# A change to a kernel

A Trainium2 kernel in raw Bass. Each change is traced through the code before it is run; then its result is given, and at the end why.

## The inputs

From the reference program:

~~~python
D_MODEL = 1024
BATCH = 1
SEQ = 256
DEPTH = 1
N_BRANCH = 4
BRANCH_W = D_MODEL // 4
POOL_WINDOWS = (2, 4, 8, 16)
POOL_GROUPS = len(POOL_WINDOWS)
POOL_GW = BRANCH_W // POOL_GROUPS
SG_HEADS = 4
SG_CHUNK = 128
SG_HD = BRANCH_W // SG_HEADS
CONV_WIDTH = 31
ATT_HEADS = 4
ATT_HD = BRANCH_W // ATT_HEADS
ATT_BLOCK = 128
COL_SIZES = (
    BRANCH_W,
    2 * BRANCH_W,
    2 * BRANCH_W,
    BRANCH_W,
    BRANCH_W,
    BRANCH_W,
    ATT_HEADS,
    N_BRANCH * D_MODEL,
)
COL_TOTAL = int(sum(COL_SIZES))
COL_SPLITS = tuple(int(i) for i in np.cumsum(COL_SIZES)[:-1])
N_EXPERTS = 64
TOP_K = 6
N_GROUPS = 8
TOPK_GROUPS = 4
EXPERT_FF = 256
SHARED_FF = 256
ROUTE_SCALE = 2.5
MOE_CHUNK = 128
EPS = 1e-6
N_MOD = 6
kernel_name = "hybrid_pool_sgmlp_conformer_fox_moe_adaln"
_drawn_inputs = setup_inputs
def setup_inputs(seed: int = 0) -> dict:
    key = jax.random.key(seed)
    ks = jax.random.split(key, 32)
    f32 = jnp.float32
    n = lambda i, shape: jax.random.normal(ks[i], shape, dtype=f32)
    L, D, E = DEPTH, D_MODEL, N_EXPERTS
    return {
        "x": n(0, (BATCH, SEQ, D)),
        "c": n(1, (BATCH, D)),
        "w_in": n(2, (L, D, COL_TOTAL)) * D ** -0.5,
        "b_f": 3.0 + 0.5 * n(3, (L, ATT_HEADS)),
        "pool_w": n(4, (L, POOL_GROUPS, POOL_GW, POOL_GW)) * POOL_GW ** -0.5,
        "pool_scale": 1.0 + 0.1 * n(5, (L, BRANCH_W)),
        "sg_ln_g": 1.0 + 0.1 * n(6, (L, BRANCH_W)),
        "sg_ln_b": 0.02 * n(7, (L, BRANCH_W)),
        "sg_w": n(8, (L, SG_HEADS, SG_CHUNK, SG_CHUNK)) * (0.5 * SG_CHUNK ** -0.5),
        "sg_b": 1.0 + 0.1 * n(9, (L, SG_HEADS, SG_CHUNK)),
        "conv_w": n(10, (L, CONV_WIDTH, BRANCH_W)) * CONV_WIDTH ** -0.5,
        "conv_b": 0.02 * n(11, (L, BRANCH_W)),
        "conv_ln_g": 1.0 + 0.1 * n(12, (L, BRANCH_W)),
        "conv_ln_b": 0.02 * n(13, (L, BRANCH_W)),
        "w_branch": n(14, (L, N_BRANCH, BRANCH_W, D)) * BRANCH_W ** -0.5,
        "w_out": n(15, (L, D, D)) * D ** -0.5,
        "mix_norm_g": 1.0 + 0.1 * n(16, (L, D)),
        "ffn_norm_g": 1.0 + 0.1 * n(17, (L, D)),
        "ada_w": n(18, (L, D, N_MOD * D)) * (0.5 * D ** -0.5),
        "ada_b": 0.02 * n(19, (L, N_MOD * D)),
        "router_w": n(20, (L, D, E)) * D ** -0.5,
        "router_bias": 0.01 * n(21, (L, E)),
        "exp_w1": n(22, (L, E, D, EXPERT_FF)) * D ** -0.5,
        "exp_w3": n(23, (L, E, D, EXPERT_FF)) * D ** -0.5,
        "exp_w2": n(24, (L, E, EXPERT_FF, D)) * EXPERT_FF ** -0.5,
        "shared_w1": n(25, (L, D, SHARED_FF)) * D ** -0.5,
        "shared_w3": n(26, (L, D, SHARED_FF)) * D ** -0.5,
        "shared_w2": n(27, (L, SHARED_FF, D)) * SHARED_FF ** -0.5,
        "final_norm_g": 1.0 + 0.1 * n(28, (D,)),
    }
def setup_inputs(seed=0):
    import zlib
    import numpy as np
    out = dict(_drawn_inputs(seed))
    spreads = {}
    factors = {'sg_ln_g': 3.095, 'sg_ln_b': 26.535, 'conv_b': 3.527, 'conv_ln_b': 3.761}
    for name, (base, spread) in spreads.items():
        noise = np.random.default_rng([zlib.crc32(name.encode()), seed]).standard_normal(out[name].shape)
        drawn = base * np.exp(spread * noise) if base else spread * noise
        out[name] = __import__('jax').numpy.asarray(drawn.astype(out[name].dtype))
    for name, factor in factors.items():
        out[name] = (out[name] * factor).astype(out[name].dtype)
    return out
~~~

## The kernel

This version passes the check below. Parts that the changes do not touch are left out, as marked.

~~~python
from contextlib import ExitStack
import concourse.bass as bass
from concourse import mybir
F32 = mybir.dt.float32
I32 = mybir.dt.int32
F32R = mybir.dt.float32r
ALU = mybir.AluOpType
ACT = mybir.ActivationFunctionType
AX = mybir.AxisListType.X
P = 128
D = 1024
T = 256
TB = T // P
KD = D // P
# ... lines 15 to 25 left out
CAP = 32
PAIRS = E // 2
MAX_PASS = P // CAP
# ... lines 29 to 32 left out
RING_PAIRS = 2
SLOTS = 6 * RING_PAIRS
STEPS = PAIRS // RING_PAIRS
GROUP = 4
BODY_PAIRS = 2 * GROUP
BODIES = PAIRS // BODY_PAIRS
BODY_STEPS = BODY_PAIRS // RING_PAIRS
SPLIT = BODIES // 2
SPARE_PAIR = BODY_PAIRS - 1
SPAN = GROUP * P
UNIT = 2048
LOW, HIGH = slice(0, UNIT // 2), slice(UNIT // 2, UNIT)
MIX = ["conv_g", "conv_a", "q", "k", "v", "sg_v", "sg_u", "pool"]
FIRST_READS = 6
# ... lines 47 to 68 left out
C_AT, C_W = {}, 0
# ... lines 70 to 75 left out
P_AT, P_W = {}, 0
# ... lines 77 to 85 left out
def decoder_layer(nc, a, out):
    with ExitStack() as ctx:
# ... lines 88 to 91 left out
        def carver(region, size):
            at = [0]
# ... lines 94 to 190 left out
        y_part = [sb(f"y_part{i}", [P, D], F32R) for i in range(2)]
        take = sb("take", [P, 2, GROUP, TB, 2 * CAP], F32R)
        give = sb("give", [P, 2, P], F32R)
        gate_parts = sb("gate_parts", [P, TB, 2, E], F32R)
        turner = sb("turner", [P, 2, P + 8], F32R)
# ... lines 196 to 201 stand in the diff
            return xg[:, k // 2, k % 2 * GROUP + m, :] if parity else xg[:, m, k % 2 * GROUP + k // 2, :]
        def gathered_row(parity, k):
            return xg[:, k // 2, k % 2 * GROUP:(k % 2 + 1) * GROUP, :] if parity else xg[:, :, k % 2 * GROUP + k // 2, :]
# ... lines 205 to 221 left out
        bank = [ctx.enter_context(nc.psum_tensor(f"bank{i}", [P, 512], F32)) for i in range(8)]
        B_UNIT = [0, 1]
        B_UNIT_0 = [0, 4]
# ... lines 225 to 232 stand in the diff
        w13_landed = [sem(f"w13_landed{r}") for r in range(RING_PAIRS)]
        w13_low = [sem(f"w13_low{r}") for r in range(RING_PAIRS)]
        w13_half = sem("w13_half")
        w2_last = sem("w2_last")
        spare_landed = sem("spare_landed")
        w2_landed = [sem(f"w2_landed{r}") for r in range(RING_PAIRS)]
        w13_used = [sem(f"w13_used{r}") for r in range(RING_PAIRS)]
        w2_used = [sem(f"w2_used{r}") for r in range(RING_PAIRS)]
        names = """x_in const_in par_in misc_in late_in bias_in v_step a_step p_step
# ... lines 242 to 250 left out
            take_built pair_gates gate_mm slot_gated gathered gath_read first_read sig1_done th_done hid_done turn_done turn_read
            sw2_gated x2_top give_read y0_done y_gated y_top y_low y_high pos_next sum_done x3_sq x3_var x3_rstd last_scaled last_done fin_done stored""".split()
        S = {n: sem(n) for n in names}
        unit_read = [sem(f"unit_read{b}") for b in range(2)]
        def cn(name, lo=0, hi=None):
            at = C_AT[name]
            return const[:, at + lo:at + (CONST[name] if hi is None else hi)]
        def pr(name, lo=0, hi=None):
            at = P_AT[name]
            return par[:, at + lo:at + (PARAM[name] if hi is None else hi)]
# ... lines 261 to 298 left out
        def _(sp):
            sp.dma_start(x_sb[:, :, :], a["x"][0].rearrange("(b p) d -> p b d", p=P)).then_inc(S["x_in"], 16)
            for u in UNITS:
                if u in BEFORE:
                    sp.wait_ge(*used_up(BEFORE[u]))
# ... lines 304 to 307 left out
                sp.dma_start(dst, src).then_inc(landed[SLOT[u]], 16)
            def load_13(r, e, w, it, cols=slice(0, UNIT)):
                sp.dma_start(ring[:, 6 * r + 2 * e + w, cols],
                             w13_src[w][bass.ds(it * (2 * RING_PAIRS) + (2 * r + e), 1), :, cols].rearrange("e p n -> (e p) n"))\
                  .then_inc(w13_low[r] if cols == LOW else w13_landed[r], 16)
            def load_2(r, e, it):
                sp.dma_start(ring[:, 6 * r + 4 + e, :],
                             w2_src[bass.ds(it * (2 * RING_PAIRS) + (2 * r + e), 1)].rearrange("e p n -> (e p) n"))\
                  .then_inc(w2_landed[r], 16)
            def load_pair(r, use, it, halves, first_e=0):
                if isinstance(use, int) and halves and use == 1:
                    sp.wait_ge(w13_half, 1)
                else:
                    sp.wait_ge(w13_used[r], use)
                for cols in ((LOW, HIGH) if halves else (slice(0, UNIT),)):
                    if isinstance(use, int) and use == 1 and cols == HIGH:
                        load_spare_half(1)
                        sp.wait_ge(w13_used[r], use)
                    for e in range(first_e, 2):
                        for w in range(first_e if cols == HIGH else 0, 2):
                            load_13(r, e, w, it, cols)
                sp.wait_ge(w2_used[r], use)
                for e in range(first_e, 2):
                    load_2(r, e, it)
            def load_body(body, of):
                for j in range(BODY_STEPS):
                    for r in range(RING_PAIRS):
                        load_pair(r, body * BODY_STEPS + j, of * BODY_STEPS + j, 2 * j + r >= BODY_PAIRS - 2)
            def load_spare_half(j):
                sp.wait_ge(*[(S["picked_done"], TB), (S["pair_gates"], 1)][j])
                sp.dma_start(spare_half[j], w2_src[2 * SPARE_PAIR][:, j * D:(j + 1) * D]).then_inc(spare_landed, 16)
            for r in range(RING_PAIRS):
                for e in range(2):
                    for w in range(2):
                        sp.wait_ge(*used_up(LAST[6 * r + 2 * e + w]))
                        load_13(r, e, w, 0)
                if r:
                    sp.wait_ge(S["acc_done"], N_GATE)
                    sp.wait_ge(S["x2_done"], 4)
                    sp.wait_ge(S["x2_sq"], 4)
                    for w in range(2):
                        sp.dma_start(spare[:, w, :], w13_src[w][2 * SPARE_PAIR]).then_inc(spare_landed, 16)
                    sp.wait_ge(S["h2_done"], TB)
                    sp.dma_start(scale_f, w13_src[0][2 * SPARE_PAIR + 1][:, HIGH]).then_inc(spare_landed, 16)
                    load_spare_half(0)
                for e in range(2):
                    sp.wait_ge(*used_up(LAST[6 * r + 4 + e]))
                    load_2(r, e, 0)
            for step in range(1, BODY_STEPS):
                for r in range(RING_PAIRS):
                    n = 2 * step + r
                    load_pair(r, step, step, n in (2, SPARE_PAIR - 1, SPARE_PAIR), 1 if n == SPARE_PAIR else 0)
            sp.wait_ge(S["npass_done"], 1)
            more = sp.value_load(n_more[0:1, 0:1], min_val=0, max_val=MAX_PASS - 1)
# ... lines 362 to 381 stand in the diff
                                 w2_src[E - 2 + e].rearrange("p (j d) -> p j d", j=2)[:, :, hf * 512:(hf + 1) * 512])\
                      .then_inc(w2_last if hf else w2_landed[1], 16)
            sp.wait_ge(w13_used[0], more * STEPS + STEPS)
            sp.dma_start(final_g, a["final_norm_g"].rearrange("(o d) -> o d", o=1).partition_broadcast(P)).then_inc(S["final_in"], 16)
            for k in range(4):
                sp.wait_ge(*[(S["fin_done"], k + 1), (S["last_done"], 1)][k == 3])
                tb, hf = 1 - k // 2, k % 2
                sp.dma_start(out[0, tb * P:(tb + 1) * P, hf * 512:(hf + 1) * 512],
                             h2[:, tb, hf * 512:(hf + 1) * 512]).then_inc(S["stored"], 16)
            sp.wait_ge(S["stored"], 64)
# ... lines 392 to 429 left out
        def _(act):
# ... lines 431 to 438 left out
            act.activation(ssq[:, 2:4], ssq[:, 0:2], ACT.Copy, scale=1.0 / D).then_inc(S["x_sq"], 1)
            act.wait_ge(S["x_var"], 1)
            act.activation(rstd[:, 2:4], rstd[:, 0:2], ACT.Sqrt).then_inc(S["x_rstd"], 1)
            for i in range(4):
                act.wait_ge(S["ada_done"], 2 * i + 2)
                act.activation(part[:, i, :], bank[i][:, :], ACT.Copy).then_inc(S["ada_read"], 1)
# ... lines 445 to 459 left out
            act.activation(f_tiles[:, :], bank[7][:, 0:T], ACT.Copy).then_inc(S["f_tiled"], 1)
# ... lines 461 to 489 left out
            def probs_turned(h):
                act.wait_ge(S["pT_done"], h + 1)
                act.activation(prob[:, h, :], bank[4 + h][:, 0:384], ACT.Copy).then_inc(S["pT_read"], 1)
# ... lines 493 to 523 left out
            act.activation(y[:, 3, :, :].rearrange("p j t -> p (j t)"), bank[4][:, :], ACT.Copy).then_inc(S["av_y"], 1)
# ... lines 525 to 533 left out
            for tb in range(TB):
                act.wait_ge(S["prod_done"], 4 * NB + tb + 1)
                for q in range(2):
                    act.activation(merged_T[:, tb, 4 * q:4 * q + 4, :], bank[2 * tb + q][:, :].rearrange("p (k t) -> p k t", k=4), ACT.Copy)\
                       .then_inc(S["mt_read"], 1)
            def square_2(k):
                cols = slice((k % 2) * 512, (k % 2 + 1) * 512)
                act.wait_ge(S["x2_done"], k + 1)
                act.activation(sig[:, k % 2, :], x_sb[:, k // 2, cols], ACT.Square, scale=1.0 / 32, accum_out=ssq[:, 4 + k:5 + k])\
# ... lines 543 to 546 left out
            def h2_turned(tb):
                for q in range(2):
                    act.wait_ge(S["h2T_done"], 2 * tb + q + 1)
                    act.activation(hT[:, 4 * q:4 * q + 4, tb * P:(tb + 1) * P],
                                   bank[OUT_BANK[2 * tb + q]][:, :].rearrange("p (k t) -> p k t", k=4), ACT.Copy)\
                       .then_inc(S["h2T_read"], 1)
            def leading(tb):
                act.activation(h_part[0][:, tb, :, :], h2[:, tb, :].rearrange("p (q k) -> p k q", k=KD), ACT.Copy)\
                   .then_inc(S["part_done"], 1)
            def score_halves(tb):
                act.wait_ge(S["sc_half"], tb + 1)
                act.activation(sc_T[:, tb, 0:P], bank[B_SCORE[tb]][:, 0:P], ACT.Copy).then_inc(S["sc_read"], 1)
# ... lines 559 to 578 left out
            shared_sigmoid(0)
            shared_sigmoid(1)
            for k in (0, 2, 4, 5, 6, 7):
# ... lines 582 to 592 stand in the diff
                   .then_inc(S["turn_read"], 1)
            def leading_y(n, room, y_at):
                for hf in range(2):
# ... lines 596 to 602 stand in the diff
                    def copy_gathered(q):
                        act.wait_ge(S["gathered"], 2 * n + (KD + 1 + q))
                        act.activation(gathered_row(1 - m // GROUP, 2 * (m % GROUP) + q),
                                       bank[B_GATH][:, :].rearrange("p (m s) -> p m s", m=GROUP), ACT.Copy)\
                           .then_inc(S["gath_read"], 1)
                    gated_hidden(n, r, step, B_HID, B_Y[0])
                    if gathers:
                        copy_gathered(0)
                    turned_hidden(n, r, B_HID)
# ... lines 612 to 625 stand in the diff
            act.wait_ge(S["x2_top"], 1)
            act.activation(hidT_s[:, :, :, :].rearrange("p b j t -> p (b j t)"), bank[B_GATH][:, :], ACT.Copy)\
               .then_inc(S["sh_TT"], 1)
            act.wait_ge(S["npass_done"], 1)
            more = act.value_load(n_more[0:1, 0:1], min_val=0, max_val=MAX_PASS - 1)
# ... lines 631 to 637 stand in the diff
                act.activation(h2[:, 0, hf * 512:(hf + 1) * 512], bank[B_OUT[hf]][:, :], ACT.Square, scale=1.0 / 32,
                               accum_out=ssq[:, hf:hf + 1]).then_inc(S["x3_sq"], 1)
            for tb in (1, 0):
# ... lines 641 to 643 left out
            act.activation(h2[:, 0, 512:D], bank[B_OUT[1]][:, :], ACT.Copy, scale=rstd[:, 10:11]).then_inc(S["last_scaled"], 1)
        @block.vector
        def _(dve):
# ... lines 647 to 657 left out
            for i in range(4):
                dve.wait_ge(S["col_done"], i + 1)
                at = slice(4 * (i // 2), 4 * (i // 2) + 4)
                link(dve.tensor_reduce(ada_c[:, i, :], bank[i][:, :].rearrange("p (c q r) -> p c q r", c=4, q=4)[:, :, :, 0],
                                       AX, ALU.add))
                if i % 2 == 0:
                    dve.tensor_tensor(s_c[:, at], ada_c[:, i, :], pr("shift_b")[:, at], ALU.add).then_inc(S["ac_done"], 1)
                else:
                    link(dve.tensor_tensor(ada_c[:, i, :], ada_c[:, i, :], pr("scale_b")[:, at], ALU.add))
                    dve.scalar_tensor_tensor(out=a_c[:, at], in0=ada_c[:, i, :], scalar=1.0, in1=pr("mix_g")[:, at],
# ... lines 668 to 708 left out
            def accumulate(i):
# ... lines 710 to 716 left out
                for q in range(4):
                    at = cact[:, 4 * half + q:4 * half + q + 1]
# ... lines 719 to 816 left out
            def cast_out(m):
                cols = slice((m % 2) * 512, (m % 2 + 1) * 512)
# ... lines 819 to 861 left out
            def residual_2(k):
                tb, cols = k // 2, slice((k % 2) * 512, (k % 2 + 1) * 512)
# ... lines 864 to 869 left out
                dve.tensor_tensor(x_sb[:, tb, cols], x_sb[:, tb, cols], gb[:, :], ALU.add).then_inc(S["x2_done"], 1)
# ... lines 871 to 880 left out
            def trailing(tb):
                dve.wait_ge(S["part_done"], tb + 1)
                dve.tensor_tensor(h_part[1][:, tb, :, :], h2[:, tb, :].rearrange("p (q k) -> p k q", k=KD),
                                  h_part[0][:, tb, :, :], ALU.subtract).then_inc(S["rest_done"], 1)
# ... lines 885 to 933 left out
            def build(m, first, before):
                sl = slice(first, first + 2) if isinstance(first, int) else bass.ds(first, 2)
                if not isinstance(first, int):
                    dve.wait_ge(S["pos_next"], before)
                pp = pos[:, :, sl].unsqueeze(3).to_broadcast([P, TB, 2, CAP])
                dve.tensor_tensor(take[:, m // GROUP, m % GROUP, :, :].rearrange("p t (e s) -> p t e s", e=2), iota_2, pp,
                                  ALU.is_equal).then_inc(S["take_built"], 2)
                dve.wait_ge(S["take_built"], before * 2 + 2)
                dve.tensor_scalar(pos[:, :, sl], pos[:, :, sl], -float(CAP), None, ALU.add).then_inc(S["pos_next"], 1)
            def pair_gates(r, first):
                sl = slice(first, first + 2) if isinstance(first, int) else bass.ds(first, 2)
                dve.tensor_copy(turner[:, r, P:P + 8].rearrange("p (t i e) -> p t i e", t=TB, i=2), gate_parts[:, :, :, sl])\
                   .then_inc(S["pair_gates"], 1)
# ... lines 947 to 959 left out
            for k in (1, 3):
                dve.wait_ge(S["gathered"], k + 1)
                dve.tensor_copy(gathered_row(0, k), bank[B_FIRST[1]][:, :].rearrange("p (m s) -> p m s", m=GROUP))\
                   .then_inc(S["first_read"], 1)
            shared_product(0)
            dve.wait_ge(S["take_built"], 2 * GROUP)
            dve.tensor_scalar(pos[:, :, 0:2 * GROUP], pos[:, :, 0:2 * GROUP], -float(CAP), None, ALU.add)\
               .then_inc(S["pos_next"], GROUP)
            for m in range(GROUP, BODY_PAIRS):
# ... lines 969 to 975 left out
            link(dve.tensor_tensor(gate_parts[:, :, 1, :], gates[:, :, :], gate_parts[:, :, 0, :], ALU.subtract))
            for r in range(2):
                link(dve.tensor_copy(turner[:, r, 0:P], ident))
# ... lines 979 to 989 stand in the diff
                dve.wait_ge(S["sig1_done"], n + 1)
                dve.tensor_tensor(th[:, :], sg1[:, :], bank[hid_at][:, 0:FF], ALU.mult).then_inc(S["th_done"], 1)
                dve.wait_ge(S["th_done"], n + 1)
                dve.wait_ge(S["slot_gated"], 4 * n + 4)
# ... lines 994 to 1000 stand in the diff
                        dve.wait_ge(w2_used[r], step + 1)
                    else:
                        dve.wait_ge(S["y0_done"], n + 1)
                    dve.tensor_tensor(bank[y_at[hf]][:, :], bank[y_at[hf]][:, :], gate_f[:, hf * 512:(hf + 1) * 512], ALU.mult)\
                       .then_inc(S["y_gated"], 1)
                    cols = slice(hf * 512, (hf + 1) * 512)
                    dve.wait_ge(S["y_top"], 2 * n + (hf + 1))
# ... lines 1008 to 1032 stand in the diff
            dve.wait_ge(S["sw2_in"], 16)
            for j in range(2):
                dve.tensor_tensor(shared_w2[:, j * D:(j + 1) * D], shared_w2[:, j * D:(j + 1) * D], gate_f, ALU.mult)\
                   .then_inc(S["sw2_gated"], 1)
            with dve.Fori(1, SPLIT) as use:
                body(use)
            dve.wait_ge(S["npass_done"], 1)
            more = dve.value_load(n_more[0:1, 0:1], min_val=0, max_val=MAX_PASS - 1)
# ... lines 1041 to 1047 stand in the diff
                link(dve.bn_stats(stats[:, hf, :], bank[B_OUT[2 + hf]][:, :]))
            link(dve.bn_aggr(mv[:, 0, :], stats[:, :, :]))
            link(dve.scalar_tensor_tensor(out=rstd[:, 9:10], in0=mv[:, 0, 0:1], scalar=mv[:, 0, 0:1], in1=mv[:, 0, 1:2],
# ... lines 1051 to 1056 left out
            for tb in (1, 0):
                dve.wait_ge(S["x3_rstd"], 2 - tb)
                for hf in range(1 + tb):
                    cols = slice(hf * 512, (hf + 1) * 512)
                    dve.scalar_tensor_tensor(out=h2[:, tb, cols], in0=bank[B_OUT[2 * tb + hf]][:, :], scalar=rstd[:, 10 + tb:11 + tb],
                                             in1=final_g[:, cols], op0=ALU.mult, op1=ALU.mult).then_inc(S["fin_done"], 1)
        @block.tensor
        def _(pe):
            def mm(o, lhsT, rhs, start=True, stop=True):
                return pe.matmul(o, lhsT, rhs, start=start, stop=stop, skip_group_check=True)
# ... lines 1067 to 1069 left out
            def ada(i):
# ... lines 1071 to 1073 left out
                for q in range(4):
                    ins = mm(bank[i // 2][32 * q:32 * q + 32, :], crep[:, 4 * (i % 2) + q, :], w[:, q, :], i % 2 == 0, i % 2 == 1)
# ... lines 1076 to 1081 left out
            def keep_busy(count):
                pe.wait_ge(S["ac_done"], 1)
                for i in range(count):
                    mm(bank[0][:, 256:512], ident, x_sb[:, 0, 0:256])
# ... lines 1086 to 1111 left out
            def forget_sum():
                pe.wait_ge(S["f_tiled"], 1)
                mm(bank[7][0:HEADS, T:2 * T], cn("fold_f"), f_tiles[:, :]).then_inc(S["f_done"], 1)
# ... lines 1115 to 1128 left out
            def logits(h):
                b = bank[4 + h]
                mm(b[:, 0:P], qa[:, h, 0:P], ka[:, h, 0:P])
                mm(b[:, P:P + T], qa[:, h, P:T], ka[:, h, :]).then_inc(S["logits_done"], 1)
# ... lines 1133 to 1285 left out
            def route_sum(tb):
                pe.wait_ge(S["sc_read"], tb + 1)
                mm(bank[B_SCORE[tb]][:, P:P + E], sc_T[:, tb, 0:P], cn("fold")).then_inc(S["sc_mm"], 1)
# ... lines 1289 to 1292 left out
            def shared_hidden(tb, first, last):
                for k in range(first, last):
                    ins = mm(bank[B_SHARED[tb]][:, :].rearrange("p (w f) -> p w f", w=2), hT[:, k, tb * P:(tb + 1) * P],
                             sw13[:, :, k, :], k == 0, k == KD - 1)
                if last == KD:
                    ins.then_inc(S["sh_done"], 1)
            def rank(tb):
                pe.wait_ge(S["picked_done"], tb + 1)
                mm(bank[B_SCORE[tb]][:, 256:256 + E], cn("strict"), picked[:, tb, :])
                mm(bank[B_SCORE[tb]][:, 256 + E:256 + 2 * E], cn("ones", 0, P), picked[:, tb, :]).then_inc(S["rank_done"], 1)
            def gather(group, k, to=B_GATH):
                for tb in range(TB):
                    rows = bank[to][:, :].rearrange("p (m t s) -> p m t s", m=GROUP, t=TB)[:, :, tb, :]
                    for i in range(2):
                        ins = mm(rows, h_part[i][:, tb, k, :], take[:, group, :, tb, :], i == 0, i == 1)
# ... lines 1308 to 1323 left out
            pe.wait_ge(S["take_built"], 2 * GROUP)
            pe.wait_ge(S["rest_done"], TB)
            first_reader = [("gath_read", 1), ("first_read", 1), ("gath_read", 2), ("first_read", 2)]
            first_reader += [("gath_read", c) for c in range(3, FIRST_READS + 1)]
            def first_gather(k):
                if k >= 2:
                    pe.wait_ge(S[first_reader[k - 2][0]], first_reader[k - 2][1])
                gather(0, k, B_FIRST[k % 2])
# ... lines 1332 to 1365 stand in the diff
                        for kk in range(KD // 2, KD):
                            first_gather(kk)
                    if first:
                        pe.wait_ge(S[first_reader[k][0]], first_reader[k][1])
                    for q in range(4):
                        side = slice(CAP * q, CAP * (q + 1))
                        if spared and q % 2 and k >= KD // 2:
                            for half, w_k in ((slice(0, FF), spare_w1[:, k - KD // 2, :]), (slice(FF, 2 * FF), w13[:, 1, 1, k, :])):
                                ins = mm(bank[hid_at][side, half], gathered_at(parity, gm, k)[:, side], w_k, False, k == KD - 1)
                            continue
                        w_k = spare_w[:, :, k, :] if spared and q % 2 == 0 else w13[:, q % 2, :, k, :]
                        ins = mm(bank[hid_at][side, :].rearrange("p (w f) -> p w f", w=2),
                                 gathered_at(parity, gm, k)[:, side], w_k, k == 0, k == KD - 1)
                    if first and k == KD // 2 - 1:
                        ins.then_inc(w13_half, 1)
                ins.then_inc(w13_used[r], 1)
            def turn_hidden(n, hid_at):
                pe.wait_ge(S["hid_done"], n + 1)
                for j in range(2):
                    ins = pe.transpose(bank[hid_at][:, j * P:(j + 1) * P], hid[:, j::2], ident)
                ins.then_inc(S["turn_done"], 1)
            def second_half(use, m, hf, y_at):
                r, spared = m % 2, isinstance(use, int) and use * BODY_PAIRS + m == SPARE_PAIR
                for j in range(2):
                    for q in range(4):
                        side = slice(CAP * q, CAP * (q + 1))
                        w2 = spare_half[j] if spared and q % 2 == 0 else ring[:, 6 * r + 4 + q % 2, j * D:(j + 1) * D]
                        ins = mm(bank[y_at[hf]][side, :], turned[:, r, j, side], w2[:, hf * 512:(hf + 1) * 512], j == 0, j == 1)
                ins.then_inc(w2_used[r] if hf else S["y0_done"], 1)
            def second_ready(use, m):
                n, r, step = use * BODY_PAIRS + m, m % 2, use * (BODY_PAIRS // 2) + m // 2
                late = r == SPARE_PAIR % 2 and not (isinstance(use, int) and n < SPARE_PAIR)
                pe.wait_ge(S["turn_read"], n + 1)
# ... lines 1399 to 1405 stand in the diff
                    opening = isinstance(use, int) and n == 1
                    r, gm, parity = m % 2, m % GROUP, m // GROUP
                    if not first and (gathers or m == GROUP):
                        pe.wait_ge(S["gath_read"], 2 * n + FIRST_READS)
                    first_products(use, m, B_HID, B_Y[0])
                    if gm == 0 and gathers:
                        pe.wait_ge(S["take_built"], 2 * n + 4 * GROUP)
                    if first:
                        pe.wait_ge(S["sh_hid"], TB)
                    if gathers:
                        gather(1 - parity, 2 * gm)
                    if not first:
                        scatter(1 - r, 0, opening)
                        pe.wait_ge(S["y_high"], n)
                        scatter(1 - r, 1, opening)
                    turn_hidden(n, B_HID)
                    if gathers:
                        pe.wait_ge(S["gath_read"], 2 * n + (FIRST_READS + 1))
                        gather(1 - parity, 2 * gm + 1)
# ... lines 1425 to 1455 stand in the diff
            pe.wait_ge(S["gath_read"], 2 * BODY_PAIRS * SPLIT + FIRST_READS)
            for tb in range(TB):
                for j in range(2):
                    ins = pe.transpose(bank[B_GATH][:, (2 * tb + j) * P:(2 * tb + j + 1) * P], hid_s[:, tb, j::2], ident)
            ins.then_inc(S["sh_T"], 1)
            for k in range(4):
                tb, hf = k // 2, k % 2
                ins = mm(bank[B_OUT[k]][:, :], ident, x_sb[:, tb, hf * 512:(hf + 1) * 512], False, False)
# ... lines 1464 to 1467 left out
            for k in range(4):
                tb, hf = k // 2, k % 2
                for j in range(2):
                    mm(bank[B_OUT[k]][:, :], hidT_s[:, tb, j, :],
                       shared_w2[:, j * D + hf * 512:j * D + (hf + 1) * 512], False, False)
            more = pe.value_load(n_more[0:1, 0:1], min_val=0, max_val=MAX_PASS - 1)
# ... lines 1474 to 1480 stand in the diff
    i, j = np.arange(P)[:, None], np.arange(P)[None, :]
    c["ident"][:] = i == j
    c["upper"][:] = i <= j
# ... lines 1484 to 1491 left out
    c["iota"][:] = np.arange(CAP)
    c["fold_f"][:] = i % 32 == np.arange(HEADS)
    c["fold"][:] = i % E == np.arange(E)
    c["thr"][:] = [CAP, 2 * CAP, 3 * CAP]
    return np.concatenate([c[n] for n in CONST], 1)
def lay_out(inp):
    import numpy as np
    ada_b = inp["ada_b"][0].reshape(6, KD, P)
    cols = [inp["c"][0].reshape(KD, P).T, inp["mix_norm_g"][0].reshape(KD, P).T, ada_b[0].T, ada_b[1].T]
    cols += [inp[n][0].reshape(2, P).T for n in ("pool_scale", "conv_b", "conv_ln_g", "conv_ln_b")]
    cols.append(inp["conv_w"][0].reshape(TAPS, 2, P).transpose(2, 1, 0).reshape(P, 2 * TAPS))
    b_f = np.zeros((P, 1), np.float32)
    b_f[0:HEADS, 0] = inp["b_f"][0]
    par = np.concatenate(cols + [b_f], 1)
# ... lines 1506 to 1536 left out
~~~

## The check

Each version is built for the chip and then run in the instruction-level simulator with its race detector on. The run must end, and the outputs must be finite and agree with the reference within bounds. A version can fail by a data race, a semaphore race, a deadlock, NaN or inf, wrong values, a read of memory that it has not written, or a refusal by the build. The simulator fills memory that was never written with NaN and refuses most reads of bytes that still belong to an earlier tile.

## Change 1, to the kernel above

~~~diff
--- before.py
+++ after.py
@@ -196,6 +196,7 @@
         turned = const[:, C_AT["inv"]:C_AT["inv"] + 4 * P].rearrange("p (r j s) -> p r j s", r=2, j=2)
         h_part = [sb(f"h_part{i}", [P, TB, KD, P], F32R) for i in range(2)]
         hid_s = router[:, :, :].rearrange("p k e -> p (k e)").rearrange("p (t f) -> p t f", t=TB)
+        give_last = h_part[0][:, 1, 0:GROUP, :]
         sc_T = turned[:, 0, :, :]
         y_last = [h_part[i][:, 0, :, :].rearrange("p k q -> p (k q)") for i in range(2)]
         def gathered_at(parity, m, k):
@@ -225,8 +226,7 @@
         B_OUT = [0, 1, 2, 3]
         B_GATH, B_HID, B_Y = 4, 5, [6, 7]
         B_FIRST = [6, 3]
-        B_LAST_HID, B_LAST_GATE = 4, 5
-        B_LAST_Y = [5, 4]
+        B_TURN = [5, 4]
         B_SCORE = [0, 1]
         B_SHARED = [7, 4]
         landed = [sem(f"landed{s}") for s in range(SLOTS)]
@@ -362,20 +362,27 @@
             with sp.Fori(1, more * BODIES + (BODIES - 1)) as b:
                 load_body(b, b % BODIES)
             last = BODIES - 1
-            for j in range(BODY_STEPS - 1):
+            for j in range(BODY_STEPS // 2):
                 for r in range(RING_PAIRS):
                     load_pair(r, (more * BODIES + last) * BODY_STEPS + j, last * BODY_STEPS + j, False)
-            use, it = (more * BODIES + last) * BODY_STEPS + BODY_STEPS - 1, STEPS - 1
-            for r in range(RING_PAIRS):
-                sp.wait_ge(w13_used[r], use)
+            def last_13(m):
+                sp.wait_ge(w13_used[m % 2], (more * BODIES + last) * BODY_STEPS + m // 2)
                 for cols in (LOW, HIGH):
                     for e in range(2):
                         for w in range(2):
-                            load_13(r, e, w, it, cols)
-            sp.wait_ge(w2_used[0], use)
-            for e in range(2):
-                load_2(0, e, it)
-            sp.wait_ge(w2_used[1], use)
+                            load_13(m % 2, e, w, last * BODY_STEPS + m // 2, cols)
+            def last_2(m):
+                sp.wait_ge(w2_used[m % 2], (more * BODIES + last) * BODY_STEPS + m // 2)
+                for e in range(2):
+                    load_2(m % 2, e, last * BODY_STEPS + m // 2)
+            last_13(4)
+            last_13(5)
+            last_2(4)
+            last_13(6)
+            last_2(5)
+            last_13(7)
+            last_2(6)
+            sp.wait_ge(w2_used[1], (more * BODIES + last) * BODY_STEPS + BODY_STEPS - 1)
             for hf in range(2):
                 for e in range(2):
                     sp.dma_start(ring[:, 10 + e, :].rearrange("p (j d) -> p j d", j=2)[:, :, hf * 512:(hf + 1) * 512],
@@ -582,11 +589,11 @@
                 act.wait_ge(S["gathered"], k + 1)
                 act.activation(gathered_row(0, k), bank[B_FIRST[k % 2]][:, :].rearrange("p (m s) -> p m s", m=GROUP), ACT.Copy)\
                    .then_inc(S["gath_read"], 1)
-            def gated_hidden(n, r, step, hid_at, gate_at):
+            def gated_hidden(n, r, step, hid_at, gate_at, col=0, room=None):
                 act.wait_ge(w13_used[r], step + 1)
                 act.activation(sg1[:, :], bank[hid_at][:, 0:FF], ACT.Sigmoid).then_inc(S["sig1_done"], 1)
                 act.wait_ge(S["slot_gated"], 4 * n + 4)
-                act.activation(give[:, r, :], bank[gate_at][:, 0:P], ACT.Copy).then_inc(S["give_read"], 1)
+                act.activation(give[:, r, :] if room is None else room, bank[gate_at][:, col:col + P], ACT.Copy).then_inc(S["give_read"], 1)
             def turned_hidden(n, r, hid_at):
                 act.wait_ge(S["turn_done"], n + 1)
                 act.activation(turned[:, r, :, :].rearrange("p k s -> p (k s)"), bank[hid_at][:, 0:2 * P], ACT.Copy)\
@@ -596,7 +603,7 @@
                     act.wait_ge(S["y_gated"], 2 * n + (hf + 1))
                     act.activation(room[:, hf * 512:(hf + 1) * 512], bank[y_at[hf]][:, :], ACT.Copy).then_inc(S["y_top"], 1)
             def body(use, final=False):
-                for m in range(BODY_PAIRS - 2 if final else BODY_PAIRS):
+                for m in range(GROUP if final else BODY_PAIRS):
                     n = use * BODY_PAIRS + m
                     r, step = m % 2, use * (BODY_PAIRS // 2) + m // 2
                     gathers = not final or m < GROUP
@@ -612,14 +619,20 @@
                     if gathers:
                         copy_gathered(1)
                     leading_y(n, y_part[0], B_Y)
-            def last_two(use):
-                n, step = use * BODY_PAIRS + (BODY_PAIRS - 2), use * (BODY_PAIRS // 2) + (BODY_STEPS - 1)
-                gated_hidden(n, 0, step, B_HID, B_Y[0])
-                turned_hidden(n, 0, B_HID)
-                gated_hidden(n + 1, 1, step, B_LAST_HID, B_LAST_GATE)
-                turned_hidden(n + 1, 1, B_LAST_HID)
+            def last_four(use):
+                n, step = use * BODY_PAIRS + GROUP, use * (BODY_PAIRS // 2) + GROUP // 2
+                gated_hidden(n, 0, step, B_TURN[0], B_Y[0], 0, give_last[:, 0, :])
+                turned_hidden(n, 0, B_TURN[0])
+                gated_hidden(n + 1, 1, step, B_TURN[1], B_TURN[0], 256, give_last[:, 1, :])
                 leading_y(n, y_part[0], B_Y)
-                leading_y(n + 1, y_last[0], B_LAST_Y)
+                turned_hidden(n + 1, 1, B_TURN[1])
+                gated_hidden(n + 2, 0, step + 1, B_TURN[0], B_TURN[1], 256, give_last[:, 2, :])
+                leading_y(n + 1, y_part[0], B_Y)
+                turned_hidden(n + 2, 0, B_TURN[0])
+                gated_hidden(n + 3, 1, step + 1, B_TURN[1], B_TURN[0], 256, give_last[:, 3, :])
+                turned_hidden(n + 3, 1, B_TURN[1])
+                leading_y(n + 2, y_part[0], B_Y)
+                leading_y(n + 3, y_last[0], B_TURN)
             with act.Fori(0, SPLIT) as use:
                 body(use)
             act.wait_ge(S["sh_T"], 1)
@@ -631,7 +644,7 @@
             with act.Fori(SPLIT, more * BODIES + (BODIES - 1)) as use:
                 body(use)
             body(more * BODIES + (BODIES - 1), True)
-            last_two(more * BODIES + (BODIES - 1))
+            last_four(more * BODIES + (BODIES - 1))
             act.activation(rstd[:, 4:5], rstd[:, 5:6], ACT.Sqrt).then_inc(S["a_step"], 1)
             for hf in range(2):
                 act.wait_ge(S["sum_done"], hf + 1)
@@ -979,11 +992,11 @@
                 pair_gates(r, 2 * r)
             shared_product(1)
             cast_out(7)
-            def slot_gates(n, r, gate_at):
+            def slot_gates(n, r, gate_at, col=0):
                 dve.wait_ge(S["gate_mm"], n + 1)
                 for tb in range(TB):
                     for e in range(2):
-                        q, at = slice(CAP * (2 * tb + e), CAP * (2 * tb + e + 1)), P + 4 * tb + e
+                        q, at = slice(CAP * (2 * tb + e), CAP * (2 * tb + e + 1)), col + P + 4 * tb + e
                         dve.tensor_reduce(slot_gate[q, r:r + 1], bank[gate_at][q, at:at + 3:2], AX, ALU.add)\
                            .then_inc(S["slot_gated"], 1)
             def hidden(n, r, hid_at):
@@ -994,7 +1007,6 @@
                 dve.scalar_tensor_tensor(out=hid[:, :], in0=th[:, :], scalar=slot_gate[:, r:r + 1],
                                          in1=bank[hid_at][:, FF:2 * FF], op0=ALU.mult, op1=ALU.mult)\
                    .then_inc(S["hid_done"], 1)
-                dve.wait_ge(S["turn_done"], n + 1)
             def split_y(n, r, step, room, y_at):
                 for hf in range(2):
                     if hf:
@@ -1008,25 +1020,37 @@
                     dve.tensor_tensor(room[1][:, cols], bank[y_at[hf]][:, :], room[0][:, cols], ALU.subtract)\
                        .then_inc(S["y_high" if hf else "y_low"], 1)
             def body(use, final=False):
-                for m in range(BODY_PAIRS - 2 if final else BODY_PAIRS):
+                for m in range(GROUP if final else BODY_PAIRS):
                     n = use * BODY_PAIRS + m
                     r = m % 2
                     slot_gates(n, r, B_Y[0])
                     hidden(n, r, B_HID)
+                    dve.wait_ge(S["turn_done"], n + 1)
                     first = (use + 1) % BODIES * (2 * BODY_PAIRS) + 2 * m
                     if not final:
                         build(m, first, n + BODY_PAIRS)
-                    if not final or m < BODY_PAIRS - 2:
-                        pair_gates(r, use % BODIES * (2 * BODY_PAIRS) + 2 * (m + 2) if m < BODY_PAIRS - 2 else first - 2 * (BODY_PAIRS - 2))
+                    pair_gates(r, use % BODIES * (2 * BODY_PAIRS) + 2 * (m + 2) if m < BODY_PAIRS - 2 else first - 2 * (BODY_PAIRS - 2))
                     split_y(n, r, use * (BODY_PAIRS // 2) + m // 2, y_part, B_Y)
-            def last_two(use):
-                n, step = use * BODY_PAIRS + (BODY_PAIRS - 2), use * (BODY_PAIRS // 2) + (BODY_STEPS - 1)
+            def last_four(use):
+                n, step = use * BODY_PAIRS + GROUP, use * (BODY_PAIRS // 2) + GROUP // 2
+                gates_at = use % BODIES * (2 * BODY_PAIRS) + 2 * GROUP
                 slot_gates(n, 0, B_Y[0])
-                hidden(n, 0, B_HID)
-                slot_gates(n + 1, 1, B_LAST_GATE)
-                hidden(n + 1, 1, B_LAST_HID)
+                hidden(n, 0, B_TURN[0])
+                pair_gates(0, gates_at + 4)
+                slot_gates(n + 1, 1, B_TURN[0], 256)
+                dve.wait_ge(S["turn_done"], n + 1)
+                hidden(n + 1, 1, B_TURN[1])
+                pair_gates(1, gates_at + 6)
                 split_y(n, 0, step, y_part, B_Y)
-                split_y(n + 1, 1, step, y_last, B_LAST_Y)
+                slot_gates(n + 2, 0, B_TURN[1], 256)
+                dve.wait_ge(S["turn_done"], n + 2)
+                hidden(n + 2, 0, B_TURN[0])
+                split_y(n + 1, 1, step, y_part, B_Y)
+                slot_gates(n + 3, 1, B_TURN[0], 256)
+                dve.wait_ge(S["turn_done"], n + 3)
+                hidden(n + 3, 1, B_TURN[1])
+                split_y(n + 2, 0, step + 1, y_part, B_Y)
+                split_y(n + 3, 1, step + 1, y_last, B_TURN)
             with dve.Fori(0, 1) as use:
                 body(use)
             dve.wait_ge(S["cast_read"], 8)
@@ -1041,7 +1065,7 @@
             with dve.Fori(SPLIT, more * BODIES + (BODIES - 1)) as use:
                 body(use)
             body(more * BODIES + (BODIES - 1), True)
-            last_two(more * BODIES + (BODIES - 1))
+            last_four(more * BODIES + (BODIES - 1))
             dve.wait_ge(S["final_in"], 16)
             for hf in range(2):
                 dve.wait_ge(S["sum_done"], hf + 1)
@@ -1332,34 +1356,40 @@
             for k in range(KD // 2):
                 first_gather(k)
             pe.wait_ge(S["npass_done"], 1)
-            def scatter(b, hf, start=False, stop=False, room=y_part):
+            def scatter(b, hf, start=False, stop=False, room=y_part, to=None):
                 for i in range(2):
                     for tb in range(TB):
                         side = slice(2 * CAP * tb, 2 * CAP * (tb + 1))
-                        ins = mm(bank[B_OUT[2 * tb + hf]][:, :], give[side, b, :], room[i][side, hf * 512:(hf + 1) * 512],
+                        ins = mm(bank[B_OUT[2 * tb + hf]][:, :], (give[:, b, :] if to is None else to)[side], room[i][side, hf * 512:(hf + 1) * 512],
                                  start and i == 0, stop and i == 1)
                 return ins
-            def pair_turned(before, n, r, parity, gm, gate_at):
+            def pair_turned(before, n, r, parity, gm, gate_at, col):
                 if before:
                     pe.wait_ge(S["y_low"], n)
                 pe.wait_ge(S["pair_gates"], n + 1)
-                mm(bank[gate_at][:, 0:P + 8], take[:, parity, gm, :, :], turner[:, r, :]).then_inc(S["gate_mm"], 1)
-            def first_products(use, m, hid_at, gate_at, y_free=True):
+                mm(bank[gate_at][:, col:col + P + 8], take[:, parity, gm, :, :], turner[:, r, :]).then_inc(S["gate_mm"], 1)
+            def first_products(use, m, hid_at, gate_at, last=False, turn_at=None):
                 n = use * BODY_PAIRS + m
                 first = isinstance(use, int) and n == 0
                 r, gm, parity = m % 2, m % GROUP, m // GROUP
                 step = use * (BODY_PAIRS // 2) + m // 2
                 spared = isinstance(use, int) and n == SPARE_PAIR
-                halves = m >= BODY_PAIRS - 2 or isinstance(use, int) and n == 2
+                halves = last or m >= BODY_PAIRS - 2 or isinstance(use, int) and n == 2
                 late = r == SPARE_PAIR % 2 and not (isinstance(use, int) and n < SPARE_PAIR)
+                overlapped = turn_at is not None
+                low = use * 64 + (32 if r else 128) + (64 if last and m >= BODY_PAIRS - 2 else 0)
                 if spared:
                     pe.wait_ge(spare_landed, 80)
                 w13 = ring[:, 6 * r:6 * r + 4, :].rearrange("p (e w) (k f) -> p e w k f", e=2, k=KD)
                 for k in range(KD):
                     if k == 0 and halves:
-                        pe.wait_ge(w13_low[r], use * 64 + 32 if m == SPARE_PAIR else use * 64 + 128 if m == SPARE_PAIR - 1 else 64)
-                    if k == (KD - 1 if first else KD // 2):
-                        pair_turned(not first and y_free, n, r, parity, gm, gate_at)
+                        pe.wait_ge(w13_low[r], low if last or m >= BODY_PAIRS - 2 else 64)
+                    if overlapped and k == 2:
+                        turn_hidden(n - 1, turn_at)
+                    if k == (KD - 1 if first else KD // 2 + 1 if overlapped else KD // 2):
+                        if overlapped:
+                            pe.wait_ge(S["turn_read"], n)
+                        pair_turned(not first and not overlapped, n, r, parity, gm, gate_at, 256 if overlapped else 0)
                     if k == (KD // 2 if halves else 0):
                         pe.wait_ge(w13_landed[r], step * 64 + (16 if late else 64))
                     if first and k == KD // 2:
@@ -1399,7 +1429,7 @@
                 pe.wait_ge(S["give_read"], n + 1)
                 pe.wait_ge(w2_landed[r], step * 32 + (16 if late else 32))
             def body(use, final=False):
-                for m in range(BODY_PAIRS - 2 if final else BODY_PAIRS):
+                for m in range(GROUP if final else BODY_PAIRS):
                     n = use * BODY_PAIRS + m
                     gathers = not final or m < GROUP
                     first = isinstance(use, int) and n == 0
@@ -1425,31 +1455,47 @@
                     second_ready(use, m)
                     for hf in range(2):
                         second_half(use, m, hf, B_Y)
-            def last_two(use):
-                m = BODY_PAIRS - 2
-                n = use * BODY_PAIRS + m
-                first_products(use, m, B_HID, B_Y[0])
+            def last_four(use):
+                n = use * BODY_PAIRS + GROUP
+                pe.wait_ge(S["gath_read"], 2 * n + FIRST_READS)
+                first_products(use, GROUP, B_TURN[0], B_Y[0], True)
                 scatter(1, 0)
                 pe.wait_ge(S["y_high"], n)
                 scatter(1, 1)
-                turn_hidden(n, B_HID)
-                pe.wait_ge(S["turn_read"], n + 1)
-                first_products(use, m + 1, B_LAST_HID, B_LAST_GATE, False)
-                turn_hidden(n + 1, B_LAST_HID)
-                second_ready(use, m)
+                first_products(use, GROUP + 1, B_TURN[1], B_TURN[0], True, B_TURN[0])
+                second_ready(use, GROUP)
                 for hf in range(2):
-                    second_half(use, m, hf, B_Y)
-                second_ready(use, m + 1)
-                second_half(use, m + 1, 0, B_LAST_Y)
+                    second_half(use, GROUP, hf, B_Y)
+                pe.wait_ge(S["give_read"], n + 2)
+                first_products(use, GROUP + 2, B_TURN[0], B_TURN[1], True, B_TURN[1])
                 pe.wait_ge(S["y_low"], n + 1)
-                scatter(0, 0)
+                scatter(0, 0, to=give_last[:, 0, :])
+                pe.wait_ge(S["y_high"], n + 1)
+                scatter(0, 1, to=give_last[:, 0, :])
+                second_ready(use, GROUP + 1)
+                for hf in range(2):
+                    second_half(use, GROUP + 1, hf, B_Y)
+                pe.wait_ge(S["give_read"], n + 3)
+                first_products(use, GROUP + 3, B_TURN[1], B_TURN[0], True, B_TURN[0])
+                pe.wait_ge(S["y_low"], n + 2)
+                scatter(1, 0, to=give_last[:, 1, :])
+                pe.wait_ge(S["y_high"], n + 2)
+                scatter(1, 1, to=give_last[:, 1, :])
+                second_ready(use, GROUP + 2)
+                second_half(use, GROUP + 2, 0, B_Y)
+                turn_hidden(n + 3, B_TURN[1])
+                second_half(use, GROUP + 2, 1, B_Y)
+                second_ready(use, GROUP + 3)
+                second_half(use, GROUP + 3, 0, B_TURN)
+                pe.wait_ge(S["y_low"], n + 3)
+                scatter(0, 0, to=give_last[:, 2, :])
                 pe.wait_ge(w2_last, 32)
-                second_half(use, m + 1, 1, B_LAST_Y)
-                pe.wait_ge(S["y_high"], n + 1)
-                scatter(0, 1)
+                second_half(use, GROUP + 3, 1, B_TURN)
+                pe.wait_ge(S["y_high"], n + 3)
+                scatter(0, 1, to=give_last[:, 2, :])
                 for hf in range(2):
-                    pe.wait_ge(S["y_high" if hf else "y_low"], n + 2)
-                    scatter(1, hf, stop=True, room=y_last).then_inc(S["sum_done"], 1)
+                    pe.wait_ge(S["y_high" if hf else "y_low"], n + 4)
+                    scatter(1, hf, stop=True, room=y_last, to=give_last[:, 3, :]).then_inc(S["sum_done"], 1)
             spare_w = spare[:, :, :].rearrange("p w (k f) -> p w k f", k=KD)
             for use in range(SPLIT):
                 body(use)
@@ -1474,7 +1520,7 @@
             with pe.Fori(SPLIT, more * BODIES + (BODIES - 1)) as use:
                 body(use)
             body(more * BODIES + (BODIES - 1), True)
-            last_two(more * BODIES + (BODIES - 1))
+            last_four(more * BODIES + (BODIES - 1))
 def constants():
     import numpy as np
     c = {n: np.zeros((P, w), np.float32) for n, w in CONST.items()}
~~~

### Trace

1. Hunks in order.
 - `give_last` is a new view of `h_part[0][:, 1, 0:4, :]`.
 - `B_TURN = [5, 4]` replaces the `B_LAST_*` banks.
 - SP: the last body loads pairs 4 to 7 in LOW/HIGH halves (`last_13`), with `last_2` for W2 of pairs 4 to 6; touches `w13_low`, `w13_landed`, `w13_used`, `w2_used`, `w2_landed`.
 - ACT: `gated_hidden` gains `col` and `room`; the final body has 4 pairs, then `last_four`.
 - DVE: `slot_gates` gains `col`; the `turn_done` wait leaves `hidden`; `last_four`.
 - PE: `scatter` gains `to`; `first_products` gains `last` and `turn_at`; `last_four` on banks 4 to 7.

2. SP counts. Let U be the last body, N = 8U+4, and pairs N..N+3. Is `low` right? For r=0, pairs 2 and 6 of the prologue give 64 each, and bodies 1..U-1 give 64 each: 128+64(U-1) = 64U+64. `last_13(4)` brings it to 64U+128, which is `use * 64 + 128`. `last_13(6)` gives 64U+192, the extra 64. For r=1, pair 7 with `first_e=1` posts two LOW loads, 32, then 64(U-1): 64U-32. Pair 5 gives 64U+32, pair 7 gives 64U+96. All match. For use=0, m=6 asks 128 and m=7 asks 32, as before. HIGH loads still post 64 to `w13_landed`, and the LOW half is k 0..3, matching the wait at `k == KD // 2`.

3. SP ordering. `last_13(4)` waits `w13_used[0]` at 4U+2, after pairs 0 and 2 of the body. `last_13(5)` waits 4U+2 on r=1. `last_2(4)` needs `w2_used[0]` 4U+2, pair 2's second half. `last_13(6)` needs 4U+3 (pair 4's first products), `last_2(5)` needs pair 3's second half, `last_13(7)` pair 5's products, `last_2(6)` pair 4's second half, and the final W2 loads pair 5's second half. Does PE ask for any load before its SP condition can be met? PE runs fp4, fp5, sh4, fp6, sh5, fp7, sh6, sh7; each load waits on something earlier in that list or on a pair before it. No cycle. Each load overwrites slots whose reader has completed.

4. `give_last` storage. Who else uses `h_part[0][:, 1]`? `gather` reads it, last in the final body at m=3. ACT's first `give_last` write waits `slot_gated` 4N+4, which follows `gate_mm` of fp4, itself behind PE's wait `gath_read >= 2n + FIRST_READS`. The m=3 copies bring `gath_read` to 2(N-1)+8 = 2N+6. The gathers are finished. `y_last` uses the `[:, 0]` plane, so it is disjoint. Whether the omitted `final_g` line aliases this plane cannot be checked; its wait on `w13_used[0]` is unchanged. Dtype F32R equals that of `give`; `to[side]` slices partitions 0:64 and 64:128 as before.

5. Bank 5 as both turn and gate bank. fp4 writes bank 5 after `turn_read` N. In fp5 at k=2, `turn_hidden(n - 1, ...)` waits `hid_done` N+1, so DVE has finished both halves of bank 5, and ACT's sigmoid precedes through `sig1_done`. At k=5 PE waits `turn_read` N+1 and then writes columns 256:392. Can ACT still be reading columns 0:256? No, that wait closes it. By the Trainium skill's PSUM page, the start flag clears bits over the whole bank in the quadrants; nothing is accumulating in bank 5 then, as fp5 accumulates in bank 4.

6. Bank reuse by fp6: bank 5 is rewritten at k=0. Its readers are `slot_gates(n + 1, 1, B_TURN[0], 256)` on DVE and the give copy on ACT. PE waits `give_read` N+2; ACT's copy itself waits `slot_gated` 4(N+1)+4. Both are closed. fp6 turns N+1 into bank 4 after `hid_done` N+2, and writes the gate to bank 4 columns 256:392 after `turn_read` N+2. fp7 mirrors with `give_read` N+3. Last, sh7 hf0 into bank 5 follows `give_read` N+4, and hf1 into bank 4 follows `turn_read` N+4, both in `second_ready`. DVE/ACT overlap on one bank: `slot_gates(n + 2)` reads bank 4 while ACT's sigmoid reads bank 5; ACT's give copy reads bank 4 only after `slot_gated`. No collision.

7. Banks 6 and 7. fp4's gate uses bank 6 after `y_low` N; sh4 waits `give_read` N+1, and bank 7 is free by `y_high` N. sh5 follows waits on `y_low` and `y_high` N+1; sh6 follows N+2. Closed.

8. DVE hazards from moving the wait. `hid` is rewritten by `hidden(n + 1)` after `turn_done` N+1, then N+2 and N+3; the ordinary body keeps an explicit wait after `hidden`. Turner: `pair_gates(0, gates_at + 4)` comes after `slot_gates(n)`, which waited `gate_mm` N+1, so the old row was consumed; likewise r=1 after N+2. Indices: `gates_at` is 8 past the body base, so +4 = 12 and +6 = 14, pairs 6 and 7. Semaphore: the prologue gives 2, so after pair N-1 it holds N+2, serving pairs N and N+1; the two calls give N+3 and N+4, which fp6 and fp7 ask. Closed.

9. ACT buffers. `sg1` is rewritten for N+1 after `turned_hidden(n)`, hence after `turn_done`, `hid_done` and the read into `th`. N+2 and N+3 follow the same pattern. `turned[:, 0]` for N+2 waits `turn_done` N+3, issued by PE after sh4; the tensor page says matmuls complete in program order. Closed.

10. `y_part`. `leading_y(N+1)` waits `y_gated`, behind `y0_done` N+2, which PE posts in sh5 after both scatters of N. For N+2, sh6 follows both scatters of N+1. Pair N+3 uses `y_last`. Each scatter waits `y_low`/`y_high` at its pair plus one, and its `give_last` slice is covered by an earlier `give_read`. Closed.

11. Deadlock, three engines together. fp5's k=2 needs DVE `hidden(N)`; that needs ACT's sigmoid and fp4's gate: available. fp5's k=5 needs ACT `turned_hidden(N)`: its turn was issued at k=2. DVE `hidden(N+1)` needs the sigmoid of N+1, which ACT runs before `leading_y(N)`. PE does sh4, giving `split_y(N)` its input; ACT then runs `turned_hidden(N+1)`, whose transposes stand at fp6 k=2 and need only `hid_done` N+2, before `split_y(N)` on DVE. fp6's k=5 needs `turn_read` N+2, behind `leading_y(N)`, which needs both halves of sh4: issued before fp6. The same chain one pair later: fp7's k=5 waits ACT past `leading_y(N+1)`, whose sh5 precedes fp7. At the end ACT puts `turned_hidden(N+3)` before `leading_y(N+2)`; PE turns after sh6 hf0 and needs only `hidden(N+3)`, which DVE runs before `split_y(N+2)`. No cycle.

12. Accumulators: banks 0 to 3 receive every pair once; `stop=True` and `sum_done` stay on pair N+3, hf0 then hf1, each after both scatters of N+2. Column ranges 256:392 fit in 512, and `slot_gates` offsets 384 to 391 match the gate columns.

13. Weighing: no fault stands. The riskiest new access is the gate matmul into bank 5 or 4, columns 256:392, beside the turned hidden; it is closed by `pe.wait_ge(S["turn_read"], n)`. The remaining doubt is an omitted alias or a builder limit. The forecast is a pass.

Verdict before the run: it passes the check (chance of passing: 86 in 100).

### Result

The version passed the check. It also gave the right result on a Trainium2 chip.

## Why change 1 passed

A near version failed with a data race:

~~~text
PsumBankConflict: PSUM bank conflict (core 0): Activation READ(bank5) and the earlier PE WRITE(bank5) both use PSUM bank 5, partitions 0-31, and nothing orders them: the earlier instruction is PE instruction #2499 and engine Activation is only synchronized with PE instructions through #2490.
Prior Instruction I-6768 :  PE Matmult wait:S[pair_gates]>=R[PE_tmp_6765] out=[dt.float32@bank5_set+256:[[512, 128], [1, 136]]] in=[dt.float32r@turner_set+136:[[272, 128], [1, 136]], dt.float32r@take_set+640:[[1024, 128], [1, 128]]] start_tensor_calc=True stop_tensor_calc=True tile_size=(128, 128) tile_position=(0, 0)  update:S[gate_mm]++1
[cut]
~~~

From that version to this one (the hunks that bear on the fault; 7 others are left out):

~~~diff
--- before.py
+++ after.py
@@ -1386,5 +1387,7 @@
                     if overlapped and k == 2:
                         turn_hidden(n - 1, turn_at)
-                    if k == (KD - 1 if first else KD // 2):
+                    if k == (KD - 1 if first else KD // 2 + 1 if overlapped else KD // 2):
+                        if overlapped:
+                            pe.wait_ge(S["turn_read"], n)
                         pair_turned(not first and not overlapped, n, r, parity, gm, gate_at, 256 if overlapped else 0)
                     if k == (KD // 2 if halves else 0):
~~~

The easiest place to break is bank 5, or its mirror bank 4, inside the overlapped `first_products`. There `turn_hidden(n - 1, turn_at)` writes columns 0:256, ACT's `turned_hidden` copies them out, and `pair_turned` then writes the gate matmul into columns 256:392 of the same bank. Disjoint columns do not help: the Trainium skill's PSUM page says two engines on one bank and quadrant collide whatever the address. The line that holds is `pe.wait_ge(S["turn_read"], n)` before `pair_turned`, which waits until that copy has completed.

The near version called `pair_turned` at `k == KD // 2` without this wait. Its message names the gate matmul (`update:S[gate_mm]++1`, out at `bank5_set+256`) against an ACT read of bank 5. The ACT instruction is not named, but it is likely the `turned_hidden` copy. After the transposes at `k == 2`, k = 2 and k = 3 issue 4 matmuls each, so the gate is the ninth PE instruction after the last transpose. That is exactly #2499 against #2490, the point ACT knows through `turn_done`. The later `k`, `KD // 2 + 1`, only leaves the copy time; the wait gives the order.

The trace in hindsight. The forecast was right. Step 5 decided it: it named the hazard that stopped the near version and closed it with the `turn_read` wait, and step 13 ranked that line first. The `low` counts, 64U+128, 64U+192, 64U+32 and 64U+96, recount correctly, as do 2N+6 for `gath_read` and N+2 for `pair_gates`. Step 4 rested on a left-out line for where `final_g` lives; the pass settles that doubt for the checker, and the chip run gave the right result. The pass also bears out the three-engine order of step 11.

To carry over. When one PSUM bank is reused at disjoint columns for a transpose being copied out and a new matmul, check that PE waits on the reader's completion semaphore before the matmul; different columns of a bank do not separate two engines.
